# A change to a kernel

A Trainium2 kernel in Tile for eight cores. Each change is traced through the code before it is run; then its result is given, and at the end why.

## The inputs

From the reference program:

~~~python
D_MODEL = 1024
BATCH = 1
SEQ = 512
DEPTH = 2
N_META = 16
CHUNK = 64
PAD = CHUNK - N_META
CONV_K = 4
RET_HEADS = 4
RET_DK = D_MODEL // 8
RET_DV = D_MODEL // 4
RET_QK = RET_HEADS * RET_DK
RET_VW = RET_HEADS * RET_DV
ROPE_BASE = 10000.0
GDN_HEADS = 4
GDN_DK = D_MODEL // 8
GDN_DV = D_MODEL // 4
GDN_QK = GDN_HEADS * GDN_DK
GDN_VW = GDN_HEADS * GDN_DV
AB_SIZES = (RET_QK, RET_QK, RET_VW, RET_VW, GDN_QK, GDN_QK, GDN_VW, GDN_HEADS, GDN_HEADS, GDN_VW)
AB_IN = 2 * RET_QK + 2 * RET_VW + 2 * GDN_QK + 2 * GDN_VW + 2 * GDN_HEADS
AB_OUT = RET_VW + GDN_VW
SSD_DINNER = 2 * D_MODEL
SSD_HEADDIM = 64
SSD_HEADS = SSD_DINNER // SSD_HEADDIM
SSD_GROUPS = 4
SSD_HPG = SSD_HEADS // SSD_GROUPS
SSD_DSTATE = 128
SSD_GN = SSD_GROUPS * SSD_DSTATE
SSD_CONV_CH = SSD_DINNER + 2 * SSD_GN
SSD_IN = SSD_DINNER + SSD_CONV_CH + SSD_HEADS
D_FF = 4 * D_MODEL
DN_ALPHA = (2 * DEPTH) ** 0.25
DN_BETA = (8 * DEPTH) ** -0.25
N_AB = (DEPTH + 1) // 2
N_C = DEPTH // 2
~~~

The reference program's inputs, by name, type and shape, before any split over the cores:

~~~text
x: bfloat16 [1, 512, 1024]
meta_tokens: bfloat16 [16, 1024]
ab_w_in: bfloat16 [1, 1024, 6152]
ab_ret_gn_w: bfloat16 [1, 1024]
ab_conv_q: bfloat16 [1, 4, 512]
ab_conv_k: bfloat16 [1, 4, 512]
ab_conv_v: bfloat16 [1, 4, 1024]
ab_A_log: bfloat16 [1, 4]
ab_dt_bias: bfloat16 [1, 4]
ab_gdn_norm_w: bfloat16 [1, 256]
ab_w_out: bfloat16 [1, 2048, 1024]
c_w_in: bfloat16 [1, 1024, 5152]
c_conv_w: bfloat16 [1, 4, 3072]
c_conv_b: bfloat16 [1, 3072]
c_A_log: bfloat16 [1, 32]
c_dt_bias: bfloat16 [1, 32]
c_D: bfloat16 [1, 32]
c_norm_w: bfloat16 [1, 2048]
c_w_out: bfloat16 [1, 2048, 1024]
mlp_w1: bfloat16 [2, 1024, 4096]
mlp_w2: bfloat16 [2, 4096, 1024]
ln1_w: bfloat16 [2, 1024]
ln1_b: bfloat16 [2, 1024]
ln2_w: bfloat16 [2, 1024]
ln2_b: bfloat16 [2, 1024]
~~~

## The kernel

This version passes the check below. Parts that the changes do not touch are left out, as marked.

~~~python
import numpy as np
import ml_dtypes
import concourse.bass as bass
from concourse import mybir
BF = mybir.dt.bfloat16
F32 = mybir.dt.float32
ACT = mybir.ActivationFunctionType
OP = mybir.AluOpType
GROUPS = [list(range(8))]
T = 528
P = 128
V = 33
HT = 264
ALPHA = 4.0 ** 0.25
# ... lines 15 to 18 left out
def _constants():
# ... lines 20 to 31 left out
    cb = np.concatenate([eye, upper] + [m.astype(np.float64) for m in masks] + [swap, cos, sin], 1)
    cf = np.concatenate([eye, upper], 1)
    ret = []
    for h in range(4):
# ... lines 36 to 40 left out
        ret.append(np.concatenate([dec * P ** -0.5, q * P ** -0.5, k, e], 1))
    return cb.astype(ml_dtypes.bfloat16), cf.astype(np.float32), np.stack(ret).astype(np.float32)
def kernel(tc, ins, outs):
# ... lines 44 to 51 left out
    with contextlib.ExitStack() as st:
        sb = st.enter_context(tc.sbuf_pool(name="main", bufs=1))
        psctx = contextlib.ExitStack()
        pp = psctx.enter_context(tc.psum_pool(name="psum", bufs=5))
        pf = psctx.enter_context(tc.psum_pool(name="psumf", bufs=3))
        share = {"oall": "wo0", "wo1": "wo0", "hT30": "hT10", "hT31": "hT11"}
        for q in range(2):
            for nm in ("part", "rec", "hid", "yR", "yA"):
                share[f"{nm}1{q}"] = f"{nm}0{q}"
            for a_ in ("l11", "l20", "l21"):
                for nm in ("zb", "sq", "hb", "rs"):
                    share[f"{a_}{q}{nm}"] = f"l10{q}{nm}"
            share[f"l11{q}z"] = f"l10{q}z"
            share[f"l21{q}z"] = f"l20{q}z"
        def S(shape, dt, name):
            return sb.tile(shape, dt, name=name, tag=share.get(name, name))
        def PS(shape, dt=F32):
# ... lines 69 to 75 stand in the diff
        def after(i, j):
            tc.add_manual_dep(i.ins, j.ins.name, mybir.DependencyInfo(mybir.DependencyClass.NoSync, mybir.DependencyReason.DATA),
                              reason="act table order")
        def behind_arms(i):
            tc.add_manual_dep(i.ins, cmp.cond_inst.name, mybir.DependencyInfo(mybir.DependencyClass.NoSync, mybir.DependencyReason.DATA),
                              reason="behind the arms")
        def table(name, fresh=False):
            i = nc.scalar.preload_act_table_set(name)
            if not fresh:
                for u in tab["users"]:
                    after(i, u)
            tab["load"], tab["users"] = i, []
        def act(*a, **kw):
            i = nc.scalar.activation(*a, **kw)
            if a[2] in (ACT.Exp, ACT.Ln, ACT.Silu):
                if tab["load"] is not None:
                    after(i, tab["load"])
                tab["users"].append(i)
            return i
        x = ins["x"]
        l0ctx = contextlib.ExitStack()
        l0 = l0ctx.enter_context(tc.sbuf_pool(name="l0", bufs=1))
        def S0(shape, dt, name):
            return l0.tile(shape, dt, name=name)
        fctx = contextlib.ExitStack()
        fp = fctx.enter_context(tc.sbuf_pool(name="front", bufs=1))
        xt = [fp.tile([P, 1024], BF, name=f"xt{i}") for i in range(4)]
        mt = fp.tile([16, 1024], BF, name="mt")
        cb = S([P, cb_np.shape[1]], BF, "cb")
        cf = S([P, cf_np.shape[1]], F32, "cf")
        ret = S([P, 258], F32, "ret")
        nc.sync.dma_start(out=mt[:], in_=ins["meta_tokens"][:, :])
        nc.sync.dma_start(out=cb[:, 0:128], in_=id_d[:, :])
# ... lines 109 to 135 left out
        def rload(which, keys, src, each):
            r0 = nrow[which]
# ... lines 138 to 155 left out
        for nm in ("ln1_w", "ln1_b", "ln2_w", "ln2_b"):
# ... lines 157 to 162 left out
        brow = S([1, 256], BF, "brow")
# ... lines 164 to 168 left out
        def big(name, kt, src, behind=None):
            t = S([P, kt, 1024], BF, name)
            for q in range(0, kt, 4):
                i = nc.sync.dma_start(out=t[:, q:q + 4, :], in_=src.rearrange("(k p) n -> p k n", p=P)[:, q:q + 4, :])
                if behind is not None:
                    tc.add_manual_dep(i.ins, behind.ins.name, mybir.DependencyInfo(mybir.DependencyClass.Sync, mybir.DependencyReason.DATA),
                                      reason="weights behind the exchange")
            return t
        wo = [None, None]
        w1 = [None, None]
        w2 = [None, None]
# ... lines 180 to 185 left out
        wo[0] = big("wo0", 16, ins["ab_w_out"][0])
        mlpw(0)
        wc = S([P, 8, 772], BF, "wc")
        Wc = ins["c_w_in"]
        ld(wc[:, :, 256:512], Wc[0, :, bass.ds(pid * 256 + 2048, 256)])
        ld(wc[:, :, 512:640], Wc[0, :, bass.ds(grp * 128 + 4096, 128)])
        ld(wc[:, :, 640:768], Wc[0, :, bass.ds(grp * 128 + 4608, 128)])
        ld(wc[:, :, 0:256], Wc[0, :, bass.ds(pid * 256, 256)])
        ld(wc[:, :, 768:772], Wc[0, :, bass.ds(pid * 4 + 5120, 4)])
        mlpw(1)
        identb = cb[:, 0:128]
        upb = cb[:, 128:256]
        mk = {b: cb[:, 256 + 128 * n:384 + 128 * n] for n, b in enumerate(LEVELS)}
        o_ = 256 + 128 * len(LEVELS)
        swapb = cb[:, o_:o_ + 128]
        cosb = cb[:, o_ + 128:o_ + 128 + T]
        sinb = cb[:, o_ + 128 + T:o_ + 128 + 2 * T]
        identf = cf[:, 0:128]
        upf = cf[:, 128:256]
        ones_ln = S([P, P], BF, "ones_ln")
        nc.vector.memset(ones_ln[:], 1.0 / 1024)
        ones_1 = S([P, P], BF, "ones_1")
        nc.vector.memset(ones_1[:], 1.0)
        ones_256 = S([P, P], BF, "ones_256")
        nc.vector.memset(ones_256[:], 1.0 / 256)
        ones_512 = S([P, P], BF, "ones_512")
        nc.vector.memset(ones_512[:], 1.0 / 512)
        eps5 = S([P, 1], F32, "eps5")
        nc.vector.memset(eps5[:], 1e-5)
        eps6 = S([P, 1], F32, "eps6")
        nc.vector.memset(eps6[:], 1e-6)
        one = S([P, 1], F32, "one")
        nc.vector.memset(one[:], 1.0)
        cA = S([P, 32], F32, "cA")
# ... lines 220 to 226 stand in the diff
        def col(key, j=0, n=1):
            which, r = rix[key]
            return (cA if which == "A" else cB)[:, r + j:r + j + n]
        def diag(key, name, eng, S=S):
            t = S([P, 4, P], BF, name)
            eng.tensor_tensor(t[:], identb.unsqueeze(1).to_broadcast([P, 4, P]), col(key, 0, 4).unsqueeze(2).to_broadcast([P, 4, P]), OP.mult)
            return t
        hT = S([P, 8, T], BF, "hT0")
        for i in range(-1, 4):
            n = 16 if i < 0 else 128
            src = mt if i < 0 else xt[i]
            t0 = 0 if i < 0 else 16 + 128 * i
            pt = PS([P, 8, n], BF)
            for k in range(8):
                nc.tensor.transpose(pt[:, k, :], src[0:n, 128 * k:128 * k + 128], cb[0:n, 0:n])
            nc.vector.tensor_copy(hT[:, 0:4, t0:t0 + n], pt[:, 0:4])
            (nc.scalar.copy if i in (0, 2) else nc.vector.tensor_copy)(hT[:, 4:8, t0:t0 + n], pt[:, 4:8])
        fctx.close()
        table(SET6, fresh=True)
        nega = S([P, 5], F32, "nega")
        scf = S([P, 14], F32, "scf")
        tab["load"], tab["users"] = None, []
        hown = [S([P, 8, V], F32, f"hown{a}") for a in range(2)]
        for a in range(2):
            nc.vector.tensor_copy(hown[a][:], hT[:, :, bass.ds(pid * V + HT * a, V)])
        def proj(wt, c0, evac):
            for j in range(2):
                p = PF([P, 264])
                for k in range(8):
                    mm(p[:], wt[:, k, c0:c0 + 128], hT[:, k, 264 * j:264 * j + 264], start=(k == 0), stop=(k == 7))
                evac(p, j)
        def softplus(sp, x, shape, pool, nm):
            def tl(s):
                return pool.tile(shape, F32, name=nm + s)
            ab, e, l, d = tl("ab"), tl("e"), tl("l"), tl("d")
            nc.vector.scalar_tensor_tensor(ab[:], x, -1.0, x, OP.mult, OP.max)
            act(e[:], ab[:], ACT.Exp, scale=-1.0)
            act(l[:], e[:], ACT.Ln, bias=one[0:shape[0]])
            nc.vector.tensor_scalar(d[:], e[:], 1.0, 1.0 - 1e-6, OP.add, OP.subtract)
            nc.vector.reciprocal(d[:], d[:])
            nc.vector.scalar_tensor_tensor(l[:], l[:], 1e-6, d[:], OP.add, OP.mult)
            nc.vector.tensor_tensor(l[:], l[:], e[:], OP.mult)
            nc.vector.scalar_tensor_tensor(sp, x, 0.0, l[:], OP.max, OP.add)
        def conv_silu(dg, src, dst, bias=None):
# ... lines 271 to 283 left out
        def proj_pre(n, engines=(0, 1)):
            def ev(p, j):
                dst = pre[n][:, 3 + 264 * j:267 + 264 * j]
# ... lines 287 to 295 left out
        yA = [S([P, 8, 2, V], BF, f"yA0{a}") for a in range(2)]
        with tc.If(pid >= 4) as cmp:
            with tc.sbuf_pool(name="ga", bufs=1) as gp:
# ... lines 299 to 301 left out
                X = G_([P, 5, P], BF, "X")
                Y = G_([P, 5, P], BF, "Y")
# ... lines 304 to 337 left out
                pg = PS([P, 5])
                mm(pg[:], upf, g[:], start=True, stop=True)
                gc = G_([P, 5], F32, "gc")
# ... lines 341 to 357 left out
                sq = {}
# ... lines 359 to 395 left out
                eR = G_([P, T], BF, "eR")
                act(eR[:, 0:512], pR[:].rearrange("p c t -> p (c t)"), ACT.Exp)
                act(eR[:, 512:T], p16[:, 0, :], ACT.Exp)
                egl = G_([P, 4], F32, "egl")
# ... lines 400 to 490 left out
                rs = G_([P, T], F32, "rs")
                gw = G_([P, 2, T], BF, "gw")
                pms = []
                for c, (t0, n) in enumerate(CH):
                    pv = PS([P, 256])
# ... lines 496 to 509 left out
                    po = PS([P, 2, n])
# ... lines 511 to 521 left out
                for gg in range(4):
# ... lines 523 to 529 left out
                    s0 = 4 * (gg % 2)
                    nc.vector.tensor_tensor(yA[gg // 2][:, s0:s0 + 4].rearrange("p s j f -> p j s f"), o[:, :, sl].rearrange("p j (s f) -> p j s f", s=4),
                                            rs[:, sl].rearrange("p (s f) -> p s f", s=4).unsqueeze(1).to_broadcast([P, 2, 4, V]), OP.mult)
        with cmp.Else():
            with tc.sbuf_pool(name="ra", bufs=1) as rp:
# ... lines 535 to 542 left out
                for n in range(2):
                    src = pre[n]
                    t1 = R_([P, T], BF, f"rt1{n}")
# ... lines 546 to 565 left out
                for c, (t0, n) in enumerate(CH):
# ... lines 567 to 576 left out
                    po = PS([P, 2, n])
                    for j in range(2):
                        mm(po[:, j, :], vt[0:n, c, 128 * j:128 * j + 128], att[0:n, c, 0:n], start=True, stop=(c == 0))
                        if c:
                            mm(po[:, j, :], Sb[:, 128 * j:128 * j + 128], qg[:, t0:t0 + n], start=False, stop=True)
                    nc.scalar.copy(o[:, :, t0:t0 + n], po[:])
                    if c < 4:
# ... lines 584 to 587 left out
                        else:
                            nc.vector.scalar_tensor_tensor(Sf[:], Sf[:], ret[:, 257:258], psu[:], OP.mult, OP.add)
                        nc.vector.tensor_copy(Sb[:], Sf[:])
                colT(cA, rowsA, 32)
                ob = R_([P, 2, T], BF, "ob")
                nc.vector.tensor_copy(ob[:], o[:])
                gw = R_([P, 2, T], BF, "gw")
                for j in range(2):
                    nc.vector.tensor_scalar(gw[:, j, :], gS[:, j, :], col("gn", j), None, OP.mult)
                table(SET6)
                for j in range(2):
                    sl = slice(264 * j, 264 * j + 264)
# ... lines 600 to 602 left out
                    nc.vector.tensor_tensor(o[:, :, sl], o[:, :, sl], pm[:].unsqueeze(1).to_broadcast([P, 2, 264]), OP.subtract)
                    act(ob[:, :, sl], o[:, :, sl], ACT.Square)
                    pv = PS([P, 264])
                    for a in range(2):
                        mm(pv[:], ones_256[:], ob[:, a, sl], start=(a == 0), stop=(a == 1))
                    rs = R_([P, 264], F32, f"rs{j}")
                    act(rs[:], pv[:], ACT.Ln, bias=eps5[:])
                    act(rs[:], rs[:], ACT.Exp, scale=-0.5)
                    nc.vector.tensor_tensor(o[:, :, sl], o[:, :, sl], rs[:].unsqueeze(1).to_broadcast([P, 2, 264]), OP.mult)
                    nc.vector.tensor_tensor(yA[j][:].rearrange("p s j f -> p j s f"), o[:, :, sl].rearrange("p j (s f) -> p j s f", s=8),
                                            gw[:, :, sl].rearrange("p j (s f) -> p j s f", s=8), OP.mult)
# ... lines 614 to 622 stand in the diff
            return late.tile(shape, dt, name=name, tag=share.get(name, name))
        def exchange(dst, src, stream, rearrange=None, repeat=None):
            with tc.collective(replica_groups=GROUPS, shared_outs=[dst], sems=1, stream=stream) as cc:
                (recv,) = cc.sems
                inc = cc.remote_dma_broadcast_einops(dst, src, remote_sem=recv, rearrange=rearrange, repeat=repeat)
# ... lines 628 to 732 stand in the diff
            after(nc.vector.tensor_copy(scf[:, 2:14], sc[:, 2:14]), op)
            act(nega[:, 1:5], scf[:, 2:6], ACT.Exp)
            nc.vector.tensor_scalar(nega[:, 1:5], nega[:, 1:5], -1.0, None, OP.mult)
            dmx = [diag(f"mx{j}", f"dmx{j}", nc.gpsimd) for j in range(2)]
            dmB = diag("mB", "dmB", nc.gpsimd)
            dmC = diag("mC", "dmC", nc.gpsimd)
            dI = S([P, 4, P], BF, "dI")
            for a in range(4):
                nc.gpsimd.tensor_scalar(dI[:, a, :], identb, scf[:, 10 + a:11 + a], None, OP.mult)
            nb = S([P, 2], F32, "nb")
            for q, key in enumerate(("mBb", "mCb")):
                nc.vector.tensor_scalar(nb[:, q:q + 1], col(key), -1.0, None, OP.mult)
            L1.update(nb=nb, dmx=dmx, dmB=dmB, dmC=dmC, dI=dI)
        def wo1_load(q0, q1, behind):
            if wo[1] is None:
                wo[1] = S([P, 16, 1024], BF, "wo1")
            for q in range(2 * q0, 2 * q1, 2):
                i = nc.sync.dma_start(out=wo[1][:, q:q + 2, :], in_=ins["c_w_out"][0].rearrange("(k p) n -> p k n", p=P)[:, q:q + 2, :])
                tc.add_manual_dep(i.ins, behind.ins.name, mybir.DependencyInfo(mybir.DependencyClass.Sync, mybir.DependencyReason.DATA),
                                  reason="weights behind the exchange")
        sb1 = st.enter_context(tc.sbuf_pool(name="m1", bufs=1))
        sbt = st.enter_context(tc.sbuf_pool(name="m1t", bufs=3))
# ... lines 755 to 761 stand in the diff
        for n in range(4):
            nc.gpsimd.memset(mpre[n][0][:, 0:3], 0.0)
        def sink0(a, z, hb):
# ... lines 765 to 781 stand in the diff
        yM = [SL([P, 8, 2, V], BF, f"yA1{a}") for a in range(2)]
# ... lines 783 to 837 stand in the diff
                    mm(pR[:, hh, :], sel[:, r:r + 1].to_broadcast([36, P]), gT[:], start=True, stop=True)
                E = sbt.tile([C, 4, C], F32, name="mE")
                nc.vector.tensor_tensor(E[:], pR[0:C], gc[:, 4 * c:4 * c + 4].unsqueeze(2).to_broadcast([C, 4, C]), OP.subtract)
                nc.vector.tensor_copy(egl[:, c, :], pR[:, :, C - 1])
                nc.vector.tensor_scalar(E[:], E[:], 0.0, None, OP.min)
# ... lines 843 to 899 stand in the diff
                if cg == 0:
                    nc.vector.tensor_copy(Sf[:], pS[:])
                else:
# ... lines 903 to 910 stand in the diff
                        hh = 2 * j + b
                        dst = py[64 * b:64 * b + 64, C * c:C * c + C]
                        mm(dst, xt[:, c, hh, :], dI[0:C, hh, 0:C], start=True, stop=False, skip_group_check=True)
                        mm(dst, xdt[:, c, hh, :], M[c][:, hh, :], start=False, stop=(cg == 0), skip_group_check=True)
# ... lines 915 to 922 stand in the diff
            rsm = S1([P, 4, V], F32, f"rsm{a}")
            pms = PL(a, [P, 4, V])
            act(ysq[:], yk, ACT.Square)
            for gg in range(4):
                for k in range(4):
                    mm(pms[:, gg, :], ones_512[:], ysq[:, 4 * gg + k, :], start=(k == 0), stop=(k == 3))
            act(rsm[:], pms[:], ACT.Ln, bias=eps6[:])
            act(rsm[:], rsm[:], ACT.Exp, scale=-0.5)
            nc.vector.tensor_tensor(yn[:], yk, col("c_norm", 0, 16).unsqueeze(2).to_broadcast([P, 16, V]), OP.mult)
# ... lines 932 to 938 stand in the diff
            oall = oalls[:, a]
# ... lines 940 to 946 stand in the diff
            if a == 0:
                nc.sync.dma_start(out=out[0, 0:17, :], in_=oall[16:V, 0, :])
# ... lines 949 to 952 stand in the diff
~~~

## The check

Each version is built for the chip and then run in the instruction-level simulator with its race detector on. The run must end, and the outputs must be finite and agree with the reference within bounds. A version can fail by a data race, a semaphore race, a deadlock, NaN or inf, wrong values, a read of memory that it has not written, or a refusal by the build. The simulator fills memory that was never written with NaN and refuses most reads of bytes that still belong to an earlier tile. Tile gives a tile its slot at its first write; tiles of one tag take their slots in the order in which the code first writes them, while other ready work may be reordered; a deadlock over slots is found when the kernel is built. The race detector takes semaphore waits and drains, with what follows from them, as order. Queue order serves between TensorE's matmuls and transposes, except in the row-tile case below; on another engine it does not order a compute instruction's write after an earlier compute instruction's read, whatever the distance. It also counts as data races, when nothing orders them, two engines on one PSUM bank and 32-partition quadrant, reads included; two matmuls from different row tiles of one tiling mode into one bank and quadrant; and two Pool instructions in which different Q7 cores both read or both write the same 16 partitions, the cores being counted from each operand's start partition. A wait on an engine's compute instruction covers its earlier compute instructions. Most reads of SBUF or PSUM bytes last written under another tensor's name are refused, padding included.

## Change 1, to the kernel above

~~~diff
--- before.py
+++ after.py
@@ -69,7 +69,17 @@
             return pp.tile(shape, dt, name="ps", tag="ps")
         def PF(shape, dt=F32):
             return pf.tile(shape, dt, name="pf", tag="pf")
-        mm = nc.tensor.matmul
+        pe = {"on": False, "last": None}
+        def chain(i):
+            if pe["on"]:
+                if pe["last"] is not None:
+                    after(i, pe["last"])
+                pe["last"] = i
+            return i
+        def mm(*a, **kw):
+            return chain(nc.tensor.matmul(*a, **kw))
+        def transpose(*a, **kw):
+            return chain(nc.tensor.transpose(*a, **kw))
         SET6 = "natural_log_exp_and_others"
         SILU = "silu_and_others"
         tab = {"load": None, "users": []}
@@ -220,7 +230,7 @@
         cB = S([P, P], F32, "cB")
         def colT(dst, rows, n, behind=None, PS=PS):
             p = PS([P, n], BF)
-            i = nc.tensor.transpose(p[:], rows[:], cb[0:n, 0:n])
+            i = transpose(p[:], rows[:], cb[0:n, 0:n])
             if behind is not None:
                 after(i, behind)
             nc.vector.tensor_copy(dst[:], p[:])
@@ -614,9 +624,10 @@
         tab["load"], tab["users"] = None, []
         l0ctx.close()
         psctx.close()
-        lanes = [st.enter_context(tc.psum_pool(name=f"lane{a}", bufs=4)) for a in range(2)]
-        def PL(a, shape, dt=F32):
-            return lanes[a].tile(shape, dt, name=f"pl{a}", tag=f"pl{a}")
+        lanes = [[st.enter_context(tc.psum_pool(name=f"lane{a}{q}", bufs=2)) for q in "sh"] for a in range(2)]
+        pe["on"] = True
+        def PL(a, shape, dt=F32, held=0):
+            return lanes[a][held].tile(shape, dt, name=f"pl{a}{held}", tag=f"pl{a}{held}")
         late = st.enter_context(tc.sbuf_pool(name="late", bufs=1))
         sbr = st.enter_context(tc.sbuf_pool(name="rot", bufs=3))
         def SL(shape, dt, name):
@@ -628,105 +639,114 @@
                 cc.wait_inc(recv, inc, acquire=[dst])
         def alltoall(dst, src, stream):
             exchange(dst, src, stream, rearrange="R p S f -> S p R f")
-        def outproj(a, wt, yr):
-            pz = PL(a, [P, 8, V])
-            for m in range(8):
-                for k in range(16):
-                    i = mm(pz[:, m, :], wt[:, k, 128 * m:128 * m + 128], yr[:, k, :], start=(k == 0), stop=(k == 15))
-            return pz, i
         def bc8(key):
             return col(key, 0, 8).unsqueeze(2).to_broadcast([P, 8, V])
-        def layernorm(lane, pz, hprev, wkey, bkey, name, want_f32=True, marks=None):
-            zb = SL([P, 8, V], BF, name + "zb")
-            sq = SL([P, 8, V], BF, name + "sq")
-            z = SL([P, 8, V], F32, name + "z")
-            rs = SL([P, V], F32, name + "rs")
-            hb = SL([P, 8, V], BF, name + "hb")
-            pst = PL(lane, [P, 2, V])
-            nc.vector.scalar_tensor_tensor(zb[:], hprev[:], ALPHA, pz[:], OP.mult, OP.add)
-            act(sq[:], zb[:], ACT.Square)
-            nc.vector.scalar_tensor_tensor(z[:], hprev[:], ALPHA, pz[:], OP.mult, OP.add)
-            for k in range(8):
-                i0 = mm(pst[:, 0, :], ones_ln[:], zb[:, k, :], start=(k == 0), stop=(k == 7))
-            for k in range(8):
-                i1 = mm(pst[:, 1, :], ones_ln[:], sq[:, k, :], start=(k == 0), stop=(k == 7))
-            if marks is not None:
-                marks += [i0, i1]
-            act(rs[:], pst[:, 0, :], ACT.Square)
-            v1 = nc.vector.tensor_tensor(rs[:], pst[:, 1, :], rs[:], OP.subtract)
-            v2 = nc.vector.tensor_scalar(rs[:], rs[:], 0.0, None, OP.max)
-            act(rs[:], rs[:], ACT.Ln, bias=eps5[:])
-            act(rs[:], rs[:], ACT.Exp, scale=-0.5)
-            after(nc.vector.tensor_tensor(z[:], z[:], pst[:, 0:1, :].to_broadcast([P, 8, V]), OP.subtract), v2)
-            nc.vector.tensor_tensor(z[:], z[:], bc8(wkey), OP.mult)
-            nc.vector.tensor_tensor(z[:], z[:], rs[:].unsqueeze(1).to_broadcast([P, 8, V]), OP.mult)
-            nc.vector.tensor_tensor(hb[:], z[:], bc8(bkey), OP.add)
-            if want_f32:
-                nc.gpsimd.tensor_tensor(z[:], z[:], bc8(bkey), OP.add)
-            return z, hb
+        class Norm:
+            def __init__(self, lane, pz, hprev, wkey, bkey, name, want_f32=True):
+                self.wkey, self.bkey, self.want = wkey, bkey, want_f32
+                self.zb = SL([P, 8, V], BF, name + "zb")
+                self.sq = SL([P, 8, V], BF, name + "sq")
+                self.z = SL([P, 8, V], F32, name + "z")
+                self.rs = SL([P, V], F32, name + "rs")
+                self.hb = SL([P, 8, V], BF, name + "hb")
+                self.lane = lane
+                nc.vector.scalar_tensor_tensor(self.zb[:], hprev[:], ALPHA, pz[:], OP.mult, OP.add)
+                act(self.sq[:], self.zb[:], ACT.Square)
+                nc.vector.scalar_tensor_tensor(self.z[:], hprev[:], ALPHA, pz[:], OP.mult, OP.add)
+            def st0(self):
+                self.pst = PL(self.lane, [P, 2, V])
+                for k in range(8):
+                    mm(self.pst[:, 0, :], ones_ln[:], self.zb[:, k, :], start=(k == 0), stop=(k == 7))
+            def st1(self):
+                z, rs, pst, hb = self.z, self.rs, self.pst, self.hb
+                for k in range(8):
+                    mm(pst[:, 1, :], ones_ln[:], self.sq[:, k, :], start=(k == 0), stop=(k == 7))
+                act(rs[:], pst[:, 0, :], ACT.Square)
+                nc.vector.tensor_tensor(rs[:], pst[:, 1, :], rs[:], OP.subtract)
+                v2 = nc.vector.tensor_scalar(rs[:], rs[:], 0.0, None, OP.max)
+                act(rs[:], rs[:], ACT.Ln, bias=eps5[:])
+                act(rs[:], rs[:], ACT.Exp, scale=-0.5)
+                after(nc.vector.tensor_tensor(z[:], z[:], pst[:, 0:1, :].to_broadcast([P, 8, V]), OP.subtract), v2)
+                nc.vector.tensor_tensor(z[:], z[:], bc8(self.wkey), OP.mult)
+                nc.vector.tensor_tensor(z[:], z[:], rs[:].unsqueeze(1).to_broadcast([P, 8, V]), OP.mult)
+                nc.vector.tensor_tensor(hb[:], z[:], bc8(self.bkey), OP.add)
+                if self.want:
+                    nc.gpsimd.tensor_tensor(z[:], z[:], bc8(self.bkey), OP.add)
+                return z, hb
+        class Out:
+            def __init__(self, l, a, wt, yr, hprev):
+                self.l, self.a, self.wt, self.yr, self.hprev = l, a, wt, yr, hprev
+                self.pz = PL(a, [P, 8, V], held=1)
+            def op(self, m0, m1):
+                for m in range(m0, m1):
+                    for k in range(16):
+                        i = mm(self.pz[:, m, :], self.wt[:, k, 128 * m:128 * m + 128], self.yr[:, k, :], start=(k == 0), stop=(k == 15))
+                if m1 == 8:
+                    self.last = i
+                    l, a = self.l, self.a
+                    if l == 0 and a == 0:
+                        layer1_constants(i)
+                    self.n = Norm(a, self.pz, self.hprev, f"ln1_w{l}", f"ln1_b{l}", f"l1{l}{a}")
+                    self.st0 = self.n.st0
+            def st1(self, t):
+                z, hb = self.n.st1()
+                gather(t, self.a, hb)
+                return z
+        class Mlp:
+            def __init__(self, l, hT, hprev, sink):
+                self.l, self.hT, self.hprev, self.sink = l, hT, hprev, sink
+                self.hid = [SL([P, 4, HT], BF, f"hid{l}{a}") for a in range(2)]
+                self.parts = [SL([P, 8, 8, V], BF, f"part{l}{a}") for a in range(2)]
+                self.recs = [SL([P, 8, HT], BF, f"rec{l}{a}") for a in range(2)]
+                self.n = [None, None]
+            def up(self, a, m0=0, m1=4):
+                l = self.l
+                for m in range(m0, m1):
+                    p = PL(a, [P, HT], held=m % 2)
+                    for k in range(8):
+                        mm(p[:], w1[l][:, k, 128 * m:128 * m + 128], self.hT[a][:, k, :], start=(k == 0), stop=(k == 7))
+                    r = sbr.tile([P, HT], F32, name="relu")
+                    act(r[:], p[:], ACT.Relu)
+                    e = nc.vector.tensor_tensor(self.hid[a][:, m, :], r[:], r[:], OP.mult)
+                    if m == 0 and l == 0 and a == 1:
+                        wo1_load(4, 6, e)
+            def down(self, a, m0=0, m1=8):
+                l = self.l
+                for m in range(m0, m1):
+                    p = PL(a, [P, HT], held=m % 2)
+                    for k in range(4):
+                        mm(p[:], w2[l][:, k, 128 * m:128 * m + 128], self.hid[a][:, k, :], start=(k == 0), stop=(k == 3))
+                    dst = self.parts[a][:, :, m, :]
+                    src = p[:].rearrange("p (s f) -> p s f", f=V)
+                    e = (nc.vector.tensor_copy if m % 2 and (a == 0 or m == 7) else nc.scalar.copy)(dst, src)
+                    if m == 0 and l == 0 and a == 0:
+                        wo1_load(0, 4, e)
+                if m1 == 8:
+                    alltoall(self.recs[a][:], self.parts[a][:].rearrange("p s m f -> p s (m f)"), a)
+            def ident(self, a):
+                l = self.l
+                q = PL(a, [P, 8, V], held=1)
+                for r in range(8):
+                    mm(q[:].rearrange("p m f -> p (m f)"), identb, self.recs[a][:, r, :], start=(r == 0), stop=(r == 7))
+                self.n[a] = Norm(a, q, self.hprev[a], f"ln2_w{l}", f"ln2_b{l}", f"l2{l}{a}", want_f32=(l == 0))
+            def st0(self, a):
+                self.n[a].st0()
+            def st1(self, a):
+                self.sink(a, *self.n[a].st1())
+            def first(self):
+                self.up(1)
+                self.ident(0)
+                self.down(1, 0, 2)
+                self.st0(0)
+                self.down(1, 2, 3)
+                self.st1(0)
+                self.down(1, 3, 8)
         def gather(t, a, hb):
             exchange(t[a][:].rearrange("p k (r f) -> p k r f", f=V), hb[:], a, repeat="R p k f -> S p k R f")
-        def mlp(l, hT, hprev, sink, between=None):
-            hid = [SL([P, 4, HT], BF, f"hid{l}{a}") for a in range(2)]
-            parts = [SL([P, 8, 8, V], BF, f"part{l}{a}") for a in range(2)]
-            recs = [SL([P, 8, HT], BF, f"rec{l}{a}") for a in range(2)]
-            def up(a):
-                for m in range(4):
-                    p = PL(a, [P, HT])
-                    for k in range(8):
-                        last = mm(p[:], w1[l][:, k, 128 * m:128 * m + 128], hT[a][:, k, :], start=(k == 0), stop=(k == 7))
-                    r = sbr.tile([P, HT], F32, name="relu")
-                    act(r[:], p[:], ACT.Relu)
-                    e = nc.vector.tensor_tensor(hid[a][:, m, :], r[:], r[:], OP.mult)
-                    if m == 0 and l == 0 and a == 1:
-                        wo1_load(4, 6, e)
-                return last
-            def down(a, behind={}):
-                for m in range(8):
-                    p = PL(a, [P, HT])
-                    for k in range(4):
-                        i = mm(p[:], w2[l][:, k, 128 * m:128 * m + 128], hid[a][:, k, :], start=(k == 0), stop=(k == 3))
-                        if k == 0 and m in behind:
-                            after(i, behind[m])
-                    dst = parts[a][:, :, m, :]
-                    src = p[:].rearrange("p (s f) -> p s f", f=V)
-                    if m % 2 and (a == 0 or m == 7):
-                        e = nc.vector.tensor_copy(dst, src)
-                    else:
-                        e = nc.scalar.copy(dst, src)
-                    if m == 0 and l == 0 and a == 0:
-                        wo1_load(0, 4, e)
-                alltoall(recs[a][:], parts[a][:].rearrange("p s m f -> p s (m f)"), a)
-            def finish(a, behind=None):
-                q = PL(a, [P, 8, V])
-                for r in range(8):
-                    i = mm(q[:].rearrange("p m f -> p (m f)"), identb, recs[a][:, r, :], start=(r == 0), stop=(r == 7))
-                    if behind is not None:
-                        after(i, behind)
-                marks = [i]
-                sink(a, *layernorm(a, q, hprev[a], f"ln2_w{l}", f"ln2_b{l}", f"l2{l}{a}", want_f32=(l == 0), marks=marks))
-                return marks
-            up(0)
-            down(0)
-            u = up(1)
-            marks = finish(0, u)
-            down(1, {0: marks[0], 2: marks[1], 3: marks[2]})
-            finish(1, between and between())
         def send(l, yA, a):
             yR = SL([P, 8, 2 * V], BF, f"yR{l}{a}")
             alltoall(yR[:], yA[a][:].rearrange("p s j f -> p s (j f)"), a)
             return yR[:].rearrange("p r (j f) -> p (r j) f", j=2)
-        def mix_out(l, wt, yk, hprev, prep):
-            t = [SL([P, 8, HT], BF, f"hT{2 * l + 1}{a}") for a in range(2)]
-            res = []
-            for a in range(2):
-                pz, op = outproj(a, wt, prep(a, yk[a]))
-                if l == 0 and a == 0:
-                    layer1_constants(op)
-                z, hb = layernorm(a, pz, hprev[a], f"ln1_w{l}", f"ln1_b{l}", f"l1{l}{a}")
-                gather(t, a, hb)
-                res.append(z)
-            return t, res
         L1 = {}
         def layer1_constants(op):
             colT(cB, rowsB, P, op, lambda sh, dt: PL(0, sh, dt))
@@ -755,7 +775,17 @@
         C = 88
         def S1(shape, dt, name):
             return sb1.tile(shape, dt, name=name, tag=name)
-        hT1, h1 = mix_out(0, wo[0], [send(0, yA, a) for a in range(2)], hown, lambda a, yk: yk)
+        hT1 = [SL([P, 8, HT], BF, f"hT1{a}") for a in range(2)]
+        yk = [send(0, yA, a) for a in range(2)]
+        o = [Out(0, a, wo[0], yk[a], hown[a]) for a in range(2)]
+        o[0].op(0, 8)
+        o[1].op(0, 1)
+        o[0].st0()
+        o[1].op(1, 3)
+        h1 = [o[0].st1(hT1), None]
+        o[1].op(3, 8)
+        o[1].st0()
+        h1[1] = o[1].st1(hT1)
         hT2 = [SL([P, 8, HT], BF, f"hT2{a}") for a in range(2)]
         h2 = [None, None]
         mpre = [[S1([P, HT + 3], BF, f"mpre{n}{a}") for a in range(2)] for n in range(4)]
@@ -765,17 +795,15 @@
             h2[a] = z
             gather(hT2, a, hb)
         def mproj(a, n, eng):
-            p = PL(a, [P, HT])
+            p = PL(a, [P, HT], held=n % 2)
             for k in range(8):
-                i = mm(p[:], wc[:, k, 256 + 128 * n:384 + 128 * n], hT2[a][:, k, :], start=(k == 0), stop=(k == 7))
+                mm(p[:], wc[:, k, 256 + 128 * n:384 + 128 * n], hT2[a][:, k, :], start=(k == 0), stop=(k == 7))
             e = (nc.vector.tensor_copy if eng == 0 else nc.scalar.copy)(mpre[n][a][:, 3:HT + 3], p[:])
+            if a == 0 and n == 0:
+                wo1_load(6, 8, e)
             if a == 0:
                 nc.gpsimd.tensor_copy(mpre[n][1][:, 0:3], mpre[n][0][:, HT:HT + 3])
-            return i, e
-        def front():
-            mproj(0, 2, 0)
-            return mproj(0, 3, 1)[0]
-        mlp(0, hT1, h1, sink0, front)
+            return e
         dmx, dmB, dmC, dI, nb = (L1[q] for q in ("dmx", "dmB", "dmC", "dI", "nb"))
         Sb = [S1([P, 256], BF, f"mSb{c}") for c in range(5)]
         Sf = S1([P, 4, 64], F32, "mSf")
@@ -783,55 +811,62 @@
         def mixer(a):
             def t1(shape, dt, name):
                 return S1(shape, dt, f"{name}{a}")
-            def PM(shape, dt=F32):
-                return PL(a, shape, dt)
+            def PM(shape, dt=F32, held=0):
+                return PL(a, shape, dt, held)
             def sig(t):
                 act(t, t, ACT.Ln, bias=one[0:t.shape[0]])
                 act(t, t, ACT.Exp, scale=-1.0)
-            pdt = PM([C, 3, 4])
-            for c in range(3):
-                for k in range(8):
-                    mm(pdt[:, c, :], hT2[a][:, k, C * c:C * c + C], wc[:, k, 768:772], start=(k == 0), stop=(k == 7))
-            dtr = t1([C, 3, 4], F32, "dtr")
-            nc.vector.tensor_tensor(dtr[:], pdt[:], scf[0:C, 6:10].unsqueeze(1).to_broadcast([C, 3, 4]), OP.add)
             dt = t1([C, 3, 4], F32, "dt")
-            softplus(dt[:], dtr[:], [C, 3, 4], sb1, f"ms{a}")
             g = t1([C, 12], F32, "mg")
-            nc.vector.tensor_tensor(g[:].rearrange("p (c h) -> p c h", c=3), dt[:], nega[0:C, 1:5].unsqueeze(1).to_broadcast([C, 3, 4]), OP.mult)
-            if a:
-                mproj(a, 2, 0)
-                mproj(a, 3, 1)
-            pg = PM([C, 12])
-            mm(pg[:], upf[0:C, 0:C], g[:], start=True, stop=True)
             gc = t1([C, 12], F32, "mgc")
-            nc.vector.tensor_copy(gc[:], pg[:])
             g3 = t1([C, 3, 12], BF, "g3")
             gr = t1([C, 12], F32, "gr")
-            nc.vector.tensor_copy(g3[:, 0, :], gc[:])
-            nc.vector.tensor_tensor(gr[:], gc[:], g3[:, 0, :], OP.subtract)
-            nc.vector.tensor_copy(g3[:, 1, :], gr[:])
-            nc.vector.tensor_tensor(g3[:, 2, :], gr[:], g3[:, 1, :], OP.subtract)
-            pgT = PM([36, C], BF)
-            nc.tensor.transpose(pgT[:], g3[:].rearrange("p a b -> p (a b)"), identb[0:C, 0:C])
             gT = t1([36, C], BF, "gT")
-            nc.vector.tensor_copy(gT[:], pgT[:])
             Bf, Cf = t1([P, HT], BF, "Bf"), t1([P, HT], BF, "Cf")
-            tb = sbt.tile([P, 768], F32, name="mtmp")
-            pbc = []
-            for q, dg in enumerate((dmB, dmC)):
-                p = PM([P, HT])
-                for k in range(4):
-                    mm(p[:], dg[:, k, :], mpre[2 + q][a][:, k:k + HT], start=(k == 0), stop=(k == 3))
-                act(tb[:, HT * q:HT * q + HT], p[:], ACT.Exp, scale=-1.0, bias=nb[:, q:q + 1])
-                pbc.append(p)
-            sig(tb[:, 0:2 * HT])
-            for q, (dst, key) in enumerate(((Bf, "mBb"), (Cf, "mCb"))):
-                nc.vector.scalar_tensor_tensor(dst[:], pbc[q][:], col(key), tb[:, HT * q:HT * q + HT], OP.add, OP.mult)
             egl = t1([P, 3, 4], F32, "megl")
             w2d = t1([C, 3, 4], F32, "mw2d")
             eR = [t1([P, 4, C], BF, f"eR{c}") for c in range(3)]
             M = [t1([C, 4, C], BF, f"M{c}") for c in range(3)]
-            for c in range(3):
+            xt, xdt, xdd = (t1([C, 3, 4, 64], BF, nm) for nm in ("xt", "xdt", "xdd"))
+            Bt = t1([C, 3, P], BF, "Bt")
+            GT = t1([C, 3, C], BF, "GT")
+            zS = t1([P, 2, HT], BF, "zS")
+            H = {}
+            def d():
+                pdt = PM([C, 3, 4])
+                for c in range(3):
+                    for k in range(8):
+                        mm(pdt[:, c, :], hT2[a][:, k, C * c:C * c + C], wc[:, k, 768:772], start=(k == 0), stop=(k == 7))
+                dtr = t1([C, 3, 4], F32, "dtr")
+                nc.vector.tensor_tensor(dtr[:], pdt[:], scf[0:C, 6:10].unsqueeze(1).to_broadcast([C, 3, 4]), OP.add)
+                softplus(dt[:], dtr[:], [C, 3, 4], sb1, f"ms{a}")
+                nc.vector.tensor_tensor(g[:].rearrange("p (c h) -> p c h", c=3), dt[:], nega[0:C, 1:5].unsqueeze(1).to_broadcast([C, 3, 4]), OP.mult)
+            def gg():
+                pg = PM([C, 12])
+                mm(pg[:], upf[0:C, 0:C], g[:], start=True, stop=True)
+                nc.vector.tensor_copy(gc[:], pg[:])
+                nc.vector.tensor_copy(g3[:, 0, :], gc[:])
+                nc.vector.tensor_tensor(gr[:], gc[:], g3[:, 0, :], OP.subtract)
+                nc.vector.tensor_copy(g3[:, 1, :], gr[:])
+                nc.vector.tensor_tensor(g3[:, 2, :], gr[:], g3[:, 1, :], OP.subtract)
+            def gt():
+                pgT = PM([36, C], BF)
+                transpose(pgT[:], g3[:].rearrange("p a b -> p (a b)"), identb[0:C, 0:C])
+                nc.vector.tensor_copy(gT[:], pgT[:])
+            def conv(q):
+                p = PM([P, HT], held=1)
+                if q == 0:
+                    H["tb"] = sbt.tile([P, 768], F32, name="mtmp")
+                tb = H["tb"]
+                for k in range(4):
+                    mm(p[:], (dmB, dmC)[q][:, k, :], mpre[2 + q][a][:, k:k + HT], start=(k == 0), stop=(k == 3))
+                act(tb[:, HT * q:HT * q + HT], p[:], ACT.Exp, scale=-1.0, bias=nb[:, q:q + 1])
+                H[q] = p
+                if q:
+                    sig(tb[:, 0:2 * HT])
+                    for q, (dst, key) in enumerate(((Bf, "mBb"), (Cf, "mCb"))):
+                        nc.vector.scalar_tensor_tensor(dst[:], H[q][:], col(key), tb[:, HT * q:HT * q + HT], OP.add, OP.mult)
+            def decay(c):
                 pR = PM([P, 4, C])
                 for hh in range(4):
                     r = 4 * c + hh
@@ -843,57 +878,61 @@
                 if a or c:
                     act(eR[c][:], pR[:], ACT.Exp)
                 act(M[c][:], E[:], ACT.Exp)
-            nc.vector.tensor_tensor(w2d[:].rearrange("p c h -> p (c h)"), egl[0:C].rearrange("p c h -> p (c h)"), gc[:], OP.subtract)
-            act(w2d[:], w2d[:], ACT.Exp)
-            act(egl[:], egl[:], ACT.Exp)
-            e0 = mproj(a, 0, 1)[1]
-            mproj(a, 1, 0)
-            if a == 0:
-                wo1_load(6, 8, e0)
-            xt, xdt, xdd = (t1([C, 3, 4, 64], BF, nm) for nm in ("xt", "xdt", "xdd"))
-            tx = sbt.tile([P, 768], F32, name="mtmp")
-            px = [PM([C, 2, 2, P]), PM([C, 1, 2, P])]
-            for c in range(3):
-                p = px[c // 2][:, c % 2]
-                mm(p.rearrange("p a b -> p (a b)"), ones_1[0:1, 0:C], brow[:], start=True, stop=False, skip_group_check=True)
-                for j in range(2):
-                    for k in range(4):
-                        mm(p[:, j, :], mpre[j][a][:, C * c + k:C * c + k + C], dmx[j][:, k, :], start=False, stop=(k == 3), skip_group_check=True)
-            act(tx[0:C, 0:512], px[0][:].rearrange("p c a b -> p (c a b)"), ACT.Exp, scale=-1.0)
-            act(tx[0:C, 512:768], px[1][:].rearrange("p c a b -> p (c a b)"), ACT.Exp, scale=-1.0)
-            sig(tx[0:C, :])
-            nc.vector.tensor_tensor(xt[:, 0:2].rearrange("p c a b -> p (c a b)"), px[0][:].rearrange("p c a b -> p (c a b)"), tx[0:C, 0:512], OP.mult)
-            nc.vector.tensor_tensor(xt[:, 2:3].rearrange("p c a b -> p (c a b)"), px[1][:].rearrange("p c a b -> p (c a b)"), tx[0:C, 512:768], OP.mult)
-            nc.vector.tensor_tensor(xdt[:], xt[:], dt[:].unsqueeze(3).to_broadcast([C, 3, 4, 64]), OP.mult)
-            for c in range(3 - a):
-                nc.gpsimd.tensor_tensor(xdd[:, c], xdt[:, c], w2d[:, c, :].unsqueeze(2).to_broadcast([C, 4, 64]), OP.mult)
-            pBt = PM([C, 3, P], BF)
-            for c in range(3):
-                nc.tensor.transpose(pBt[:, c, :], Bf[:, C * c:C * c + C], identb)
-            Bt = t1([C, 3, P], BF, "Bt")
-            nc.vector.tensor_copy(Bt[:], pBt[:])
-            pG = PM([C, 3, C])
-            for c in range(3):
-                mm(pG[:, c, :], Bf[:, C * c:C * c + C], Cf[:, C * c:C * c + C], start=True, stop=True)
-            GT = t1([C, 3, C], BF, "GT")
-            nc.vector.tensor_tensor(GT[:], pG[:], upb[0:C, 0:C].unsqueeze(1).to_broadcast([C, 3, C]), OP.mult)
-            for c in range(3):
-                nc.vector.tensor_tensor(M[c][:], M[c][:], GT[:, c, :].unsqueeze(1).to_broadcast([C, 4, C]), OP.mult)
-                if a or c:
-                    (nc.gpsimd if c < 2 else nc.vector).tensor_tensor(eR[c][:], eR[c][:], Cf[:, C * c:C * c + C].unsqueeze(1).to_broadcast([P, 4, C]), OP.mult)
-            zS = t1([P, 2, HT], BF, "zS")
-            tz = sbt.tile([P, 768], F32, name="mtmp")
-            pz = []
-            for n in range(2):
-                p = PM([P, HT])
+                if c == 2:
+                    nc.vector.tensor_tensor(w2d[:].rearrange("p c h -> p (c h)"), egl[0:C].rearrange("p c h -> p (c h)"), gc[:], OP.subtract)
+                    act(w2d[:], w2d[:], ACT.Exp)
+                    act(egl[:], egl[:], ACT.Exp)
+            def convx(u):
+                if u == 0:
+                    H["tx"] = sbt.tile([P, 768], F32, name="mtmp")
+                tx = H["tx"]
+                n = 2 - u
+                px = PM([C, n, 2, P], held=1)
+                for c in range(2 * u, 2 * u + n):
+                    p = px[:, c % 2]
+                    mm(p.rearrange("p a b -> p (a b)"), ones_1[0:1, 0:C], brow[:], start=True, stop=False, skip_group_check=True)
+                    for j in range(2):
+                        for k in range(4):
+                            mm(p[:, j, :], mpre[j][a][:, C * c + k:C * c + k + C], dmx[j][:, k, :], start=False, stop=(k == 3), skip_group_check=True)
+                t = tx[0:C, 512 * u:512 * u + 256 * n]
+                pv = px[:].rearrange("p c a b -> p (c a b)")
+                cs = slice(2 * u, 2 * u + n)
+                act(t, pv, ACT.Exp, scale=-1.0)
+                sig(t)
+                nc.vector.tensor_tensor(xt[:, cs].rearrange("p c a b -> p (c a b)"), pv, t, OP.mult)
+                nc.vector.tensor_tensor(xdt[:, cs], xt[:, cs], dt[:, cs].unsqueeze(3).to_broadcast([C, n, 4, 64]), OP.mult)
+            def xd():
+                for c in range(3 - a):
+                    nc.gpsimd.tensor_tensor(xdd[:, c], xdt[:, c], w2d[:, c, :].unsqueeze(2).to_broadcast([C, 4, 64]), OP.mult)
+            def bt():
+                pBt = PM([C, 3, P], BF)
+                for c in range(3):
+                    transpose(pBt[:, c, :], Bf[:, C * c:C * c + C], identb)
+                nc.vector.tensor_copy(Bt[:], pBt[:])
+                pG = PM([C, 3, C])
+                for c in range(3):
+                    mm(pG[:, c, :], Bf[:, C * c:C * c + C], Cf[:, C * c:C * c + C], start=True, stop=True)
+                nc.vector.tensor_tensor(GT[:], pG[:], upb[0:C, 0:C].unsqueeze(1).to_broadcast([C, 3, C]), OP.mult)
+                for c in range(3):
+                    nc.vector.tensor_tensor(M[c][:], M[c][:], GT[:, c, :].unsqueeze(1).to_broadcast([C, 4, C]), OP.mult)
+                    if a or c:
+                        (nc.gpsimd if c < 2 else nc.vector).tensor_tensor(eR[c][:], eR[c][:], Cf[:, C * c:C * c + C].unsqueeze(1).to_broadcast([P, 4, C]), OP.mult)
+            def zp(n):
+                if n == 0:
+                    H["tz"] = sbt.tile([P, 768], F32, name="mtmp")
+                tz = H["tz"]
+                p = PM([P, HT], held=1)
                 for k in range(8):
                     mm(p[:], wc[:, k, 128 * n:128 * n + 128], hT2[a][:, k, :], start=(k == 0), stop=(k == 7))
                 act(tz[:, HT * n:HT * n + HT], p[:], ACT.Exp, scale=-1.0)
-                pz.append(p)
-            sig(tz[:, 0:2 * HT])
-            for n in range(2):
-                nc.vector.tensor_tensor(zS[:, n, :], pz[n][:], tz[:, HT * n:HT * n + HT], OP.mult)
-            for c in range(3 - a):
+                H[f"z{n}"] = p
+                if n:
+                    sig(tz[:, 0:2 * HT])
+                    for n in range(2):
+                        nc.vector.tensor_tensor(zS[:, n, :], H[f"z{n}"][:], tz[:, HT * n:HT * n + HT], OP.mult)
+            def state(c):
+                if c > 2 - a:
+                    return
                 cg = 3 * a + c
                 pS = PM([P, 4, 64])
                 mm(pS[:].rearrange("p a b -> p (a b)"), Bt[:, c, :], xdd[:, c].rearrange("p a b -> p (a b)"), start=True, stop=True)
@@ -903,8 +942,8 @@
                     nc.vector.tensor_tensor(Sf[:], Sf[:], egl[:, c, :].unsqueeze(2).to_broadcast([P, 4, 64]), OP.mult)
                     nc.vector.tensor_tensor(Sf[:], Sf[:], pS[:], OP.add)
                 nc.scalar.copy(Sb[cg][:], Sf[:].rearrange("p a b -> p (a b)"))
-            for j in range(2):
-                py = PM([P, HT])
+            def out(j):
+                py = PM([P, HT], held=j)
                 for c in range(3):
                     cg = 3 * a + c
                     for b in range(2):
@@ -915,8 +954,14 @@
                         if cg:
                             mm(dst, Sb[cg - 1][:, 64 * hh:64 * hh + 64], eR[c][:, hh, :], start=False, stop=True, skip_group_check=True)
                 nc.vector.tensor_tensor(yM[a][:, :, j, :], py[:].rearrange("p (s f) -> p s f", s=8), zS[:, j, :].rearrange("p (s f) -> p s f", s=8), OP.mult)
-            return send(1, yM, a)
-        yk = [mixer(a) for a in range(2)]
+            st = {"d": d, "g": gg, "t": gt, "B": lambda: conv(0), "C": lambda: conv(1), "x": lambda: convx(0), "w": lambda: convx(1),
+                  "T": bt, "X": xd, "z": lambda: zp(0), "Z": lambda: zp(1), "y": lambda: out(0), "Y": lambda: out(1)}
+            for n, e in ((0, 1), (1, 0), (2, 0), (3, 1)):
+                st[f"p{n}"] = lambda n=n, e=e: mproj(a, n, e)
+            for c in range(3):
+                st[f"r{c}"] = lambda c=c: decay(c)
+                st[f"s{c}"] = lambda c=c: state(c)
+            return st
         def group_norm(a, yk):
             ysq = sb1.tile([P, 16, V], BF, name="ysq", tag=f"zS{a}")
             yn = sb1.tile([P, 16, V], BF, name="yn", tag=f"xt{a}")
@@ -932,7 +977,46 @@
             nc.vector.tensor_tensor(yn[:].rearrange("p (g k) f -> p g k f", g=4), yn[:].rearrange("p (g k) f -> p g k f", g=4),
                                     rsm[:].unsqueeze(2).to_broadcast([P, 4, 4, V]), OP.mult)
             return yn
-        hT3, h3 = mix_out(1, wo[1], yk, h2, group_norm)
+        mix = [mixer(a) for a in range(2)]
+        def run(a, names):
+            for nm in names.split():
+                mix[a][nm]()
+        ml = Mlp(0, hT1, h1, sink0)
+        ml.up(0)
+        ml.down(0)
+        ml.first()
+        run(0, "p2 d p3")
+        ml.ident(1)
+        run(0, "p0")
+        ml.st0(1)
+        run(0, "p1")
+        ml.st1(1)
+        run(0, "B C g x t r0 w r1 r2 X z T Z")
+        run(1, "d p2")
+        run(0, "s0")
+        run(1, "p3")
+        run(0, "s1")
+        run(1, "p0")
+        run(0, "s2")
+        run(1, "p1")
+        run(0, "y Y")
+        yk = [send(1, yM, 0), None]
+        run(1, "B C g x t r0 w r1 r2 X z")
+        yn = group_norm(0, yk[0])
+        run(1, "T Z")
+        hT3 = [SL([P, 8, HT], BF, f"hT3{a}") for a in range(2)]
+        o0 = Out(1, 0, wo[1], yn, h2[0])
+        o0.op(0, 2)
+        run(1, "s0")
+        o0.op(2, 5)
+        run(1, "s1")
+        o0.op(5, 8)
+        run(1, "y Y")
+        yk[1] = send(1, yM, 1)
+        o0.st0()
+        h3 = [o0.st1(hT3), None]
+        o1 = Out(1, 1, wo[1], group_norm(1, yk[1]), h2[1])
+        o1.op(0, 8)
         out = outs[0]
         oalls = S([V, 2, 8, 1024], BF, "oall")
         def sink1(a, z, hb):
@@ -940,7 +1024,7 @@
             orow = SL([V, 1024], BF, f"orow{a}")
             po = PL(a, [P, 8, P], BF)
             for k in range(8):
-                nc.tensor.transpose(po[0:V, k, :], hb[:, k, :], identb)
+                transpose(po[0:V, k, :], hb[:, k, :], identb)
             for g in range(2):
                 (nc.scalar.copy if g else nc.vector.tensor_copy)(orow[:, 512 * g:512 * g + 512], po[0:V, 4 * g:4 * g + 4].rearrange("p k f -> p (k f)"))
             exchange(oall, orow[:], a, repeat="R p f -> S p R f")
@@ -949,4 +1033,14 @@
                 nc.sync.dma_start(out=out[0, 17:248, :].rearrange("(r p) f -> p r f", p=V), in_=oall[:, 1:8, :])
             else:
                 nc.sync.dma_start(out=out[0, 248:512, :].rearrange("(r p) f -> p r f", p=V), in_=oall)
-        mlp(1, hT3, h3, sink1)
+        ml = Mlp(1, hT3, h3, sink1)
+        ml.up(0, 0, 1)
+        o1.st0()
+        ml.up(0, 1, 2)
+        h3[1] = o1.st1(hT3)
+        ml.up(0, 2, 4)
+        ml.down(0)
+        ml.first()
+        ml.ident(1)
+        ml.st0(1)
+        ml.st1(1)
~~~

### Trace

1. Hunks, in order.
 - `pe`, `chain`, `mm`, `transpose`: once on, each TensorE instruction gets a NoSync edge to the one before it.
 - `colT`: uses the wrapped `transpose`.
 - PSUM: two lane pools of 4 slots become four pools of 2, `lanes[a][held]`, tags `pl00`, `pl01`, `pl10`, `pl11`.
 - `outproj`, `layernorm`, `mlp`, `mix_out` become classes `Norm`, `Out`, `Mlp`; the `after` marks go.
 - Layer 0's output projection is interleaved by hand.
 - `mproj` takes `held=n % 2`, and `wo1_load(6, 8, e)` moves into it.
 - `mixer` becomes a dictionary of steps; the two `px` tiles are made in two steps.
 - A driver runs the steps; `sink1` uses `transpose`; layer 1's MLP is driven by hand.

2. PSUM space. Two lanes times two pools times `bufs=2` is 8 slots. The largest tiles are `px` at u=0 (2·2·128·4 = 2048 B) and `po` (8·128·2 = 2048 B), one bank each. `psctx.close()` comes before the four pools, so all 8 banks are available.

3. Can the TensorE chain close a cycle? Each edge points to an instruction created earlier. Data edges also point back in code. The remaining way is a slot: a tile's first write waits for an older tile of its tag whose last reader stands later in the code. So each tag has to be walked.

4. Lane 0, `pl01` (held), 2 slots. `o[0].pz` is read completely in `Norm.__init__`, called when `m1 == 8`. `up(0)` and `down(0)` put odd m here and evacuate in the same trip. `ident(0)`'s `q` is read at once; p3 and p1 are copied out at once. B holds one slot; C takes the other and, under `if q:`, reads both. x follows C and w follows x, each with its readers inside `convx`. z is held, T uses the other tag, and Z takes the second slot, whose previous tile w has its readers before z. Y, then `o0.pz`, follow. At most two tiles are live.

5. Lane 0, `pl00`. The `colT` tile is copied at once. `pst` lives from `st0` to `st1`; between them stand only lane 1 steps (`o[1].op(1, 3)`, later `self.down(1, 2, 3)`). Then p2, d, p0, g, t, r0 to r2, pBt, pG, s0 to s2, y and `pms` each have their readers in their own step. Never more than two are live.

6. Lane 1. `o[1].pz` is open on `pl11` across `o[0].st0()` and `o[0].st1(hT1)`, which use lane 0. During `ml.ident(1)`, p0, `st0(1)`, p1, `st1(1)`, the other steps are lane 0's. Mixer 1 has lane 0's pattern; B to Z are separated only by `group_norm(0, ...)`, on `pl00`. In the last MLP `o1.st0()` holds `pl10` while `ml.up(0, 1, 2)` uses lane 0. No slot cycle.

7. SBUF tags with one slot. Is any first write ahead of an old read? `l10{q}zb/sq/hb/rs` are taken in the order l10, l20, l11, l21; each Norm's `st1` and its exchange stand before the next Norm of that lane. `l11{q}z` takes `l10{q}z`, last read when l20's `Norm.__init__` reads `hprev`. `l21{q}z` takes `l20{q}z`, last read in l11's. `ysq` on `zS0` and `yn` on `xt0` follow `run(0, "y Y")`, the last reads of both; for lane 1 `group_norm(1, ...)` also follows Y. The new names are written in full before they are read.

8. `wo1` on `wo0`. Its first write is `wo1_load(0, 4, e)` in `down(0)`, after `o[1].op(3, 8)`, the last reader of `wo[0]`. Loads cover k of 0–7, 8–11 and 12–15; the last is at a=0, n=0, so `wo[1]` exists before `Out(1, 0, wo[1], ...)`. `oall` follows `o1.op(0, 8)` because `sink1` first runs in the second `ml.first()`. `hT30`, `hT31` and `yR1{q}` also come after the last reads of their predecessors.

9. Rotating `mtmp`, 3 slots: tb, tx, tz of lane 0, then of lane 1, whose B stands after lane 0's Y. `tb` is read over 0:528 by `sig` only after B wrote 0:264 and C wrote 264:528. `convx(0)` writes and reads `tx[0:C, 0:512]`; `convx(1)` uses 512:768. `mE` and `relu` are consumed in their own step.

10. Are the steps ordered for values? Lane 0: p2, d, p3, p0, p1, then "B C g x t r0 w r1 r2 X z T Z". x reads `mpre[0]`, `mpre[1]` (p0, p1) and `dt` (d). t needs `g3` (g); r needs `gT` and `gc`. X needs `w2d`, made at c=2, and `xdt` from x and w. T needs `Bf`, `Cf` (C) and `M`. s0 needs `Bt`, `xdd` and `egl` after its exponential. Every producer is earlier.

11. Lane 1's d and p2 run between lane 0's steps, yet `hT2[1]` was gathered by `ml.st1(1)`. Its `mpre[n][1][:, 0:3]` comes from lane 0's `mproj`, also earlier. `Sf` goes cg 0, 1, 2 in lane 0, then 3, 4; `if c > 2 - a: return` matches `range(3 - a)` for `xdd`. `Sb[2]` exists before lane 1's y.

12. `px` over two steps: u=0 covers c=0,1; u=1 has n=1, c=2, index `c % 2` = 0, slice 2:3. `t` is [88, 512], then [88, 256], as is `pv`.

13. Accumulation. The Trainium skill's PSUM page says a matmul that starts a group clears the written-bits of its bank and quadrants, not the data. `pst[:, 0]` is finished in `st0` before `st1` starts `pst[:, 1]`; `pz` finishes each m before the next, even across split `op` calls; `py` and `px` finish each piece in order. Other matmuls that fall between use other tiles, hence other banks.

14. Removed waits: the `after` marks of `finish` and `down` were order hints of NoSync class. Data edges through the tiles are still Tile's, which gives readers semaphores. TensorE starts and completes matmuls in order by the TensorE page, and an added NoSync edge loses no needed wait. In `colT` one edge to `op` is added twice, by `chain` and by `behind`; it is redundant in meaning.

15. Scopes. `st` and `out` inside `mixer` are local. `layer1_constants`, `gather` and `wo1_load` are bound before the first call. `Mlp(1, hT3, h3, sink1)` keeps the list `h3`, filled at index 1 before `ident(1)`. `held=m % 2` indexes a list of two. Engines and operand shapes are otherwise those of the old lines; `transpose` writes BF tiles.

16. Exchanges per lane keep the order projection, gather, all-to-all, gather, and every core issues them alike. `down(1, 3, 8)` alone triggers lane 1's all-to-all, after m=0 to 2 were written.

17. Weighing. No fault followed from any printed line. The riskiest new access is a held PSUM tile under a total TensorE order, B with C and z with Z on two slots. It is closed by `if q:` and `if n:`, whose readers come before the next tile of that tag. The left-out lines and the builder's treatment of the doubled edge remain uncertain. The forecast is a pass.

Verdict before the run: it passes the check (chance of passing: 84 in 100).

### Result

The version passed the check.

## Why change 1 passed

A near version read memory that it had not written, or went out of bounds:

~~~text
concourse.bass_interp.WorkerFailure: Worker process crashed during simulation: 1 (exit code 1), 4 (exit code 1), 5 (exit code 1)
Worker 1 raised RuntimeError: Attempt to read data for sbuf tensor mw2d0_1696 (id: 170) accessed memory that's uninitialized
(The other workers' errors are in this exception's `raised`, and on stderr.)
~~~

From that version to this one:

~~~diff
--- before.py
+++ after.py
@@ -800,4 +800,6 @@
                 mm(p[:], wc[:, k, 256 + 128 * n:384 + 128 * n], hT2[a][:, k, :], start=(k == 0), stop=(k == 7))
             e = (nc.vector.tensor_copy if eng == 0 else nc.scalar.copy)(mpre[n][a][:, 3:HT + 3], p[:])
+            if a == 0 and n == 0:
+                wo1_load(6, 8, e)
             if a == 0:
                 nc.gpsimd.tensor_copy(mpre[n][1][:, 0:3], mpre[n][0][:, HT:HT + 3])
@@ -900,5 +902,6 @@
                 nc.vector.tensor_tensor(xt[:, cs].rearrange("p c a b -> p (c a b)"), pv, t, OP.mult)
                 nc.vector.tensor_tensor(xdt[:, cs], xt[:, cs], dt[:, cs].unsqueeze(3).to_broadcast([C, n, 4, 64]), OP.mult)
-                for c in range(2 * u, min(2 * u + n, 3 - a)):
+            def xd():
+                for c in range(3 - a):
                     nc.gpsimd.tensor_tensor(xdd[:, c], xdt[:, c], w2d[:, c, :].unsqueeze(2).to_broadcast([C, 4, 64]), OP.mult)
             def bt():
@@ -953,5 +956,5 @@
                 nc.vector.tensor_tensor(yM[a][:, :, j, :], py[:].rearrange("p (s f) -> p s f", s=8), zS[:, j, :].rearrange("p (s f) -> p s f", s=8), OP.mult)
             st = {"d": d, "g": gg, "t": gt, "B": lambda: conv(0), "C": lambda: conv(1), "x": lambda: convx(0), "w": lambda: convx(1),
-                  "T": bt, "z": lambda: zp(0), "Z": lambda: zp(1), "y": lambda: out(0), "Y": lambda: out(1)}
+                  "T": bt, "X": xd, "z": lambda: zp(0), "Z": lambda: zp(1), "y": lambda: out(0), "Y": lambda: out(1)}
             for n, e in ((0, 1), (1, 0), (2, 0), (3, 1)):
                 st[f"p{n}"] = lambda n=n, e=e: mproj(a, n, e)
@@ -989,5 +992,5 @@
         run(0, "p1")
         ml.st1(1)
-        run(0, "B C g x t r0 w r1 r2 z T Z")
+        run(0, "B C g x t r0 w r1 r2 X z T Z")
         run(1, "d p2")
         run(0, "s0")
@@ -999,5 +1002,5 @@
         run(0, "y Y")
         yk = [send(1, yM, 0), None]
-        run(1, "B C g x t r0 w r1 r2 z")
+        run(1, "B C g x t r0 w r1 r2 X z")
         yn = group_norm(0, yk[0])
         run(1, "T Z")
~~~

The place that could most easily have broken is the hand-written step order, because Tile derives waits from the order in which the code writes and reads. `w2d` is filled only in `decay(2)`, step r2, under `if c == 2:`. Its reader is the Pool multiply into `xdd`. In the version that passed, that multiply sits in `xd`, step X, and both driver strings run "r0 w r1 r2 X", so the subtract and `act(w2d[:], w2d[:], ACT.Exp)` come first.

The near version kept the multiply inside `convx`, over `range(2 * u, min(2 * u + n, 3 - a))`, and ran "x t r0 w r1 r2". Step x then read `w2d[:, 0]` and `w2d[:, 1]` before r2 had written anything. No earlier writer existed, so no wait could be made, and the message names `mw2d0`, lane 0's tile, as uninitialized. The rule comes from the message and the code: a read written ahead of its producer gets no dependency on it.

The `wo1_load(6, 8, e)` call and its condition also differ: without them the near version never loaded k of 12 to 15 of `wo[1]`, but the message does not concern that. On a chip the early read would take whatever those bytes held; not run.

The held PSUM pairs stay safe because `if q:` and `if n:` read both tiles before that tag's next tile.

The trace in hindsight. The forecast was right. Step 10 decided it: "X needs `w2d`, made at c=2" is exactly the order the near version broke, although the final step ranked the held PSUM pairs as riskier.

Step 10 has one false clause: lane 0's s0 does not need `egl`, because `cg` is 0 there and the step only copies `pS`. Lane 0's `state` first reads `egl` at s1, after r2 has made its exponential, so the conclusion stands.

The pass settles, for this build, the doubled edge in `colT` and the left-out lines that the last step kept open. Step 16's order of exchanges across cores rested on the printed calls alone.

To carry over. When a kernel body is cut into named steps run from an order string, check for each step that every tile it reads has its writing step earlier in the string, especially values made only at the last trip of another step, as `w2d` is at c equal to 2.
